# A change to a kernel

A Trainium2 kernel in raw Bass. Each change is traced through the code before it is run; then its result is given, and at the end why.

## The inputs

From the reference program:

~~~python
D_MODEL = 1024
BATCH = 1
SEQ = 256
DEPTH = 2
CHUNK = 64
Q_BLOCK = 128
NORM_EPS = 1e-6
NEG_INF = -1e30
N_EVEN = (DEPTH + 1) // 2
N_ODD = DEPTH // 2
RWKV_HEAD_DIM = 64
RWKV_WIDTH = D_MODEL // 2
RWKV_HEADS = RWKV_WIDTH // RWKV_HEAD_DIM
DECAY_LORA = 64
ICLR_LORA = 64
GATE_LORA = 160
RWKV_GN_EPS = 1e-5 * RWKV_HEAD_DIM
RWKV_SPLITS = (RWKV_WIDTH, 2 * RWKV_WIDTH, 3 * RWKV_WIDTH,
               3 * RWKV_WIDTH + DECAY_LORA, 3 * RWKV_WIDTH + DECAY_LORA + ICLR_LORA)
RWKV_COLS = 3 * RWKV_WIDTH + DECAY_LORA + ICLR_LORA + GATE_LORA
S5_WIDTH = D_MODEL - RWKV_WIDTH
S5_GROUP = 16
S5_GROUPS = S5_WIDTH // S5_GROUP
S5_STATE = 64
S5_DT_MIN = 1e-3
S5_DT_MAX = 1e-1
IN_COLS = RWKV_COLS + S5_WIDTH
MIX_WIDTH = RWKV_WIDTH + S5_WIDTH
DIFF_HEAD_DIM = 64
DIFF_V_DIM = 2 * DIFF_HEAD_DIM
DIFF_HEADS = D_MODEL // DIFF_V_DIM
DIFF_WIDTH = DIFF_HEADS * DIFF_V_DIM
MEM_LEN = 256
MEM_HEADS = 4
MEM_HEAD_DIM = D_MODEL // MEM_HEADS
D_FF = 2816
N_EXPERTS = 8
TOP_K = 2
def setup_inputs(seed=0):
    out = dict(first_inputs(seed))
    for name, value in second_inputs(seed + 1).items():
        if name != "x":
            out[name + "_2"] = value
    return out
def setup_inputs(seed=0):
    import zlib
    import numpy as np
    out = dict(_drawn_inputs(seed))
    spreads = {}
    factors = {'norm_xattn': 4.277,
     'norm_mem': 3.4,
     'xa_q_gain': 3.645,
     'xa_k_gain': 3.684,
     'rw_k_k': 7.463,
     's5_lam_re': 200.0,
     's5_b_glu': 2.719,
     'da_lam_q1': 25.817,
     'q_norm_2': 3.664,
     'conv_b_2': 5.832,
     'da_q_gain': 4.366,
     'da_k_gain': 4.727,
     'da_lam_k2': 4.632,
     'da_sub_gain': 4.121,
     'moe_b_router': 16.68}
    for name, (base, spread) in spreads.items():
        noise = np.random.default_rng([zlib.crc32(name.encode()), seed]).standard_normal(out[name].shape)
        drawn = base * np.exp(spread * noise) if base else spread * noise
        out[name] = jnp.asarray(drawn.astype(out[name].dtype))
    for name, factor in factors.items():
        out[name] = (out[name] * factor).astype(out[name].dtype)
    return out
~~~

## The kernel

This version passes the check below. Parts that the changes do not touch are left out, as marked.

~~~python
from contextlib import ExitStack
import numpy as np
import concourse.bass as bass
from concourse import mybir
F32 = mybir.dt.float32
F32R = mybir.dt.float32r
ALU = mybir.AluOpType
ACT = mybir.ActivationFunctionType
AX_X = mybir.AxisListType.X
P = 128
T = 256
TT = T // P
D = 1024
# ... lines 14 to 20 left out
N_EXPERTS = 8
D_FE = 3584
# ... lines 23 to 53 left out
    half = np.arange(64)
# ... lines 55 to 60 left out
    half = 16
# ... lines 62 to 80 left out
        self.sem, self.base, self.total = sem, 0, 0
# ... lines 82 to 84 left out
    def at(self, n):
        return self.base + n
class Chunk:
    def __init__(self, slot, use, src, dst, pos):
        self.slot, self.use, self.src, self.dst, self.pos = slot, use, src, dst, pos
        self.release = None
def build(nc, ins, out, stop):
    with ExitStack() as ctx:
# ... lines 93 to 95 left out
        def sig(name):
            if name not in signals:
                signals[name] = Signal(ctx.enter_context(nc.semaphore(name)))
            return signals[name]
# ... lines 100 to 105 left out
        ident = sb("ident", P)
# ... lines 107 to 112 left out
        both = ctx.enter_context(nc.psum_tensor("bank01", [P, 2, 512], F32))
        bank = [both[:, 0], both[:, 1]]
# ... lines 115 to 130 left out
        def take_parts(name, *shape):
            used[0] += -used[0] % APART
            start = used[0]
            take(*shape)
            return nc.alloc_sbuf_tensor_at(name, [P, *shape], F32R, offset=scratch_at + 4 * start)
# ... lines 136 to 190 left out
        def stay_on(pe, b, count):
            for _ in range(count):
                pe.matmul(bank[b][:, 0:P], ones[:], ones[:], start=True, stop=True)
        COLS = {}
        loads = []
        at = [0]
# ... lines 197 to 230 left out
        at[0] = 2 * P
# ... lines 232 to 261 left out
        class Weights:
# ... lines 263 to 267 left out
            def add(self, chunks):
                first = len(self.chunks)
# ... lines 270 to 328 left out
        def wide_rows(pe, c, half, banks, x, between=None):
# ... lines 330 to 404 left out
        def out_and_carry(c0, ready, gain, plain=False, early=None, begun=None, last_square=True):
            rebase()
            marks, first = [], tile_no[0]
            if begun:
                first = begun[0]
# ... lines 410 to 436 left out
            def _(act):
                for n in range(DT):
                    act.wait_ge(evicted.sem, first + n + 1)
# ... lines 440 to 473 left out
        def attend(items, last, on=None, meanwhile=None, left=None):
# ... lines 475 to 543 left out
            def _(dve):
                for i in range(N + 4 + tail):
# ... lines 546 to 578 left out
                    if on is None and 4 <= i < N + 4:
# ... lines 580 to 584 left out
                        dve.tensor_tensor(dst[1], src, dst[0].bitcast(F32), ALU.subtract).then_inc(stored.sem, stored.tick())
# ... lines 586 to 634 left out
        def cross_attention(l, plan_, memory=None):
# ... lines 636 to 655 left out
            first, marks = tile_no[0], []
# ... lines 657 to 703 left out
            def _(act):
# ... lines 705 to 714 left out
                for n in range(N):
# ... lines 716 to 719 left out
                    if n < 2 * G:
                        act.wait_ge(evicted.sem, first + n + 1)
# ... lines 722 to 731 left out
                if memory:
                    roots(3)
                    act.wait_ge(evicted.sem, first + N + 1)
# ... lines 735 to 792 left out
        def up_and_down(xp, acts, c0, free, ready, after=None, wide=False, begin=None, emptied=None,
                        by_token=None, halves_from=None):
            acts_lo = sig("acts_lo")
# ... lines 796 to 815 left out
            def _(pe):
# ... lines 817 to 839 left out
                for d in range(FT // 2):
                    c = c0 + FT + d
                    weights.need(pe, c)
                    pe.wait_ge(acts_lo.sem, acts_lo.at(2 * d + 2))
# ... lines 844 to 883 left out
        def round_act(act, i, prod, acts):
            act.wait_ge(sig("multiplied").sem, sig("multiplied").at(i + 1))
            act.activation(acts[:, 0, i], prod[:, i % 2], ACT.Copy).then_inc(sig("acts_hi").sem, sig("acts_hi").tick())
        def rest_of_act(pool, i, prod, acts):
            acts_hi, acts_lo = sig("acts_hi"), sig("acts_lo")
            pool.wait_ge(acts_hi.sem, acts_hi.at(i + 1))
            pool.tensor_tensor(acts[:, 1, i], prod[:, i % 2], acts[:, 0, i].bitcast(F32), ALU.subtract)\
                .then_inc(acts_lo.sem, acts_lo.tick())
# ... lines 892 to 897 left out
        def swiglu(plan_, gain_next):
# ... lines 899 to 904 left out
            scaled, gated, widened, multiplied = sig("gate_scaled"), sig("gated"), sig("gate_widened"), sig("multiplied")
            acts_hi, acts_lo = sig("acts_hi"), sig("acts_lo")
# ... lines 907 to 913 left out
            def _(act):
# ... lines 915 to 918 left out
                for n in range(NT + 2):
                    i = 2 * (n // 4) + n % 2
                    if n < NT and n % 4 < 2:
# ... lines 922 to 924 left out
                        act.activation(sg[:, i % 2], gs[:, i % 2], ACT.Silu).then_inc(gated.sem, gated.tick())
# ... lines 926 to 932 left out
            def _(pool):
                for i in range(0, FT, 2):
                    for j in (i, i + 1):
                        pool.wait_ge(gated.sem, gated.at(j + 1))
                        if j >= 2:
                            pool.wait_ge(multiplied.sem, multiplied.at(j - 1))
# ... lines 939 to 943 left out
            def _(dve):
                dve.wait_ge(x_rooted.sem, x_rooted.at(1))
                for n in range(NT):
                    i = 2 * (n // 4) + n % 2
                    dve.wait_ge(tiles_done.sem, marks[n])
                    if n % 4 < 2:
                        if i >= 2:
                            dve.wait_ge(gated.sem, gated.at(i - 1))
# ... lines 952 to 956 left out
                    else:
                        if i >= 2:
                            dve.wait_ge(acts_lo.sem, acts_lo.at(i - 1))
# ... lines 960 to 963 left out
                        dve.tensor_tensor(prod[:, i % 2], src, sgr[:, i % 2], ALU.mult)\
                           .then_inc(multiplied.sem, multiplied.tick())
# ... lines 966 to 975 left out
        def diff_mixer(plan_):
# ... lines 977 to 987 left out
            ready, first, marks = x_ready(), tile_no[0], []
# ... lines 989 to 1028 left out
            def _(act):
                root_x(act, rows=True, load=True)
                for n in range(N):
# ... lines 1032 to 1036 left out
                    if n < 2 * DT:
                        if n == 4:
                            act.wait_ge(summed.sem, summed.at(1))
                        act.wait_ge(evicted.sem, first + n + 1)
# ... lines 1041 to 1218 left out
        def add_y(y, root, post, after, src=None):
# ... lines 1220 to 1271 left out
        def hybrid_chunks(l):
            w = ins["w_in_2"][l]
            def of(*starts):
                first = None
                for a in starts:
                    n = weights.add(col_chunks(w, (a, a + 256)))
                    first = n if first is None else first
# ... lines 1279 to 1289 left out
        def hybrid(l, plan_, wide):
# ... lines 1291 to 1330 left out
            c_, f_, a_ = plan_["c"], plan_["f"], plan_["a"]
# ... lines 1332 to 1341 left out
            first, ready, marks = tile_no[0], x_ready(), {}
# ... lines 1343 to 1680 left out
        def conv_ffn(l, plan_, gain, x_first):
# ... lines 1682 to 1691 left out
            based, convolved, gelu, multiplied = (sig(n) for n in ("based", "convolved", "gelu", "multiplied"))
            scaled, normed = sig("y_scaled"), sig("normed")
            acts_hi, acts_lo = sig("acts_hi"), sig("acts_lo")
# ... lines 1695 to 1721 left out
            def _(act):
                root_x(act)
                weights.upper(act, c0 + SPLITS + 2)
                for n in range(NT + 2):
                    i = 2 * (n // 4) + n % 2
                    if n < NT:
# ... lines 1728 to 1740 left out
                        if n % 4 >= 2:
                            act.wait_ge(convolved.sem, convolved.at(n - 1))
                            if i >= 2:
                                act.wait_ge(multiplied.sem, multiplied.at(i - 1))
# ... lines 1745 to 1767 left out
            def _(dve):
# ... lines 1769 to 1771 left out
                for n in range(NT + 1):
# ... lines 1773 to 1793 left out
                    if n >= 3 and (n - 3) % 4 < 2:
# ... lines 1795 to 1798 left out
                        if i >= 2:
                            dve.wait_ge(acts_lo.sem, acts_lo.at(i - 1))
                        dve.tensor_tensor(prod[:, i % 2], gl[:, i % 2], u[:, 2 + q], ALU.mult)\
                           .then_inc(multiplied.sem, multiplied.tick())
# ... lines 1803 to 1991 left out
        def front(y, k0, v0, mixed):
# ... lines 1993 to 2042 left out
            first, second, late = ([c_ for c_ in pieces if c_[0] // P in ns] for ns in ((0,), (1,), (2, 3, 4)))
# ... lines 2044 to 2061 left out
            def _(pool):
                pool.memset(tables, 0.0).then_inc(cleared.sem, cleared.tick())
                pool.memset(ones[:], 1.0).then_inc(cleared.sem, cleared.tick())
                for c_, v_ in ((EPS_COL, EPS), (ZERO_COL, 0.0), (GN_COL, 1e-5 * 64), (RS_COL, 9 * LN2), (ONE_COL, 1.0)):
                    pool.memset(misc[:, c_:c_ + 1], v_).then_inc(cleared.sem, cleared.tick())
# ... lines 2067 to 2087 left out
            def _(act):
                act.dma_start(mrow, ins["mem"][0].rearrange("(t p) d -> p t d", p=P)).then_inc(memory_in.sem, memory_in.tick(16))
                act.dma_start(ident[:], ins["c_ident"]).then_inc(consts_in.sem, consts_in.tick(16))
# ... lines 2091 to 2123 left out
            def _(pe):
# ... lines 2125 to 2133 left out
                pe.transpose(bank[2][:, 0:P], tables[:, 0], ident[:]).then_inc(turned.sem, turned.tick())
# ... lines 2135 to 2358 left out
            def _(dve):
                def o(i_):
                    ordered(dve, dve_own, i_)
                def table_rows(m, g0, g1, a_, b_):
                    gs = slice(g0, g1)
# ... lines 2364 to 2367 left out
                    o(dve.tensor_tensor(cosw[:, gs, m:2 * m], a_, b_, ALU.subtract))
# ... lines 2369 to 2409 left out
                o(dve.tensor_tensor(c_i, c_i, t0, ALU.subtract))
                o(dve.tensor_tensor(c_i, c_i, k1, ALU.mult))
                cr, ci = (v_[:, :, None].to_broadcast([P, S, 16]) for v_ in (c_r, c_i))
                for dst, (x1, x2, op) in enumerate(((0, 1, ALU.subtract), (1, 0, ALU.add))):
# ... lines 2414 to 2438 left out
                for p in range(S // 2):
# ... lines 2440 to 2451 left out
                    o(dve.tensor_tensor(pa[:, :, 1], pa[:, :, 1], pb[:, :, 0], ALU.subtract))
# ... lines 2453 to 2471 left out
        def rwkv(y, v0, mixed, late, plan_):
# ... lines 2473 to 2488 left out
            glu_made, gated, v_made, reset_in = sig("glu_made"), sig("glu_gated"), sig("v_made"), sig("rw_resets")
# ... lines 2490 to 2497 left out
            blended, floored, summed_up, cut = sig("rw_blended"), sig("floored"), sig("rw_summed"), sig("rw_cut")
            raised_e, mixed_rk, turned, copied = sig("rw_exps"), sig("rw_rk"), sig("turned"), sig("copied")
            factors, curved = sig("rw_factors"), sig("gated")
            left, cleared, centering = sig("rw_banks_left"), sig("rw_cleared"), sig("rw_centered")
            lower, upper = slice(0, 64), slice(64, P)
# ... lines 2503 to 2507 left out
            def _(pe):
# ... lines 2509 to 2514 left out
                def raise_(part):
                    for j in range(4):
                        n = 4 * part + j
                        b = bank[raise_bank(n)][:, 0:T]
                        cs = slice(j * P, (j + 1) * P)
# ... lines 2520 to 2534 left out
                def factor_turns():
                    for i, src in enumerate((kf, bf)):
                        pe.wait_ge(factors.sem, factors.at(i + 1))
                        for j in range(4):
                            mm = pe.transpose(bank[2 + i][:, j * P:(j + 1) * P], src[:, j, 0:P], ident[:])
# ... lines 2540 to 2547 left out
                    pe.wait_ge(squared.sem, squared.at(2 * u_ + 2))
                    for q in range(2):
                        mm = pe.matmul(bank[4 + u_][:, q * T:(q + 1) * T], half_ones[:], sq[:, 2 * u_ + q], start=True, stop=True)
                    mm.then_inc(summed.sem, summed.tick())
                memory_values(1)
# ... lines 2553 to 2558 stand in the diff
                    pe.wait_ge(mixed_rk.sem, mixed_rk.at(2 * u_ + 2))
                    for q in range(2):
                        mm = pe.matmul(bank[6 + u_][:, q * T:(q + 1) * T], half_ones[:], prev[:, 2 * u_ + q], start=True, stop=True)
                    mm.then_inc(summed_up.sem, summed_up.tick())
                need(pe, glu[0][0])
                pe.wait_ge(floored.sem, floored.at(2))
# ... lines 2565 to 2572 left out
            def _(act):
# ... lines 2574 to 2589 left out
                for u in range(2):
                    act.wait_ge(floored.sem, floored.at(u + 1))
# ... lines 2592 to 2613 left out
                for n in range(4):
                    act.wait_ge(glu_made.sem, glu_made.at(n // 2 * 2 + 2))
                    act.activation(sg[:, n], bank[4 + n // 2][:, n % 2 * T:(n % 2 + 1) * T], ACT.Sigmoid,
                                   bias=colv("s5_b_glu", 1, n)).then_inc(gated.sem, gated.tick())
            @block.vector
            def _(dve):
                def o(i_):
                    ordered(dve, dve_own, i_)
                dve.scalar_tensor_tensor(out=center, in0=half_ones[:], scalar=-1.0 / 64, in1=ident[:], op0=ALU.mult, op1=ALU.add)\
# ... lines 2623 to 2629 left out
                dve.tensor_tensor(jc(cen), jc(cum), jc(cum)[:, :, 63:64].to_broadcast([P, 4 * CH, P]), ALU.subtract)\
                   .then_inc(cut.sem, cut.tick())
                dve.wait_ge(cut.sem, cut.at(1))
                dve.tensor_tensor(et, cen, ld, ALU.subtract).then_inc(cut.sem, cut.tick())
                for u in range(2):
                    dve.wait_ge(summed.sem, summed.at(u + 1))
                    dve.tensor_scalar(rstd[:, u], bank[4 + u][:, :], 1e-24, None, ALU.max)\
                       .then_inc(floored.sem, floored.tick())
# ... lines 2638 to 2668 left out
            glu_gated, g_taken = gated.at(4), taken.at(12)
# ... lines 2670 to 2682 left out
            gained, y_hi, y_lo, gates_in = sig("rw_gained"), sig("parts_hi"), sig("parts_lo"), sig("floored")
# ... lines 2684 to 2695 left out
            def rows_of_head(hd):
                return slice(64 * (hd % 2), 64 * (hd % 2) + 64)
# ... lines 2698 to 2716 left out
            def _(pe):
                def made_products(n):
                    i, cc, jj = n // 4, n % 4 // 2, n % 2
                    src = (bf, kf)[i]
                    for x in range(2):
                        j, s = 2 * jj + x, cc * P
                        for q in range(2):
                            rows = slice(64 * q, 64 * q + 64)
                            pe.matmul(made_in(n, q)[lower, x], src[rows, j, s:s + 64], kr[rows, j, cc], start=True, stop=True)
                        for q in range(2):
                            rows = slice(64 * q, 64 * q + 64)
# ... lines 2728 to 2735 left out
                def first_turn(gr):
                    pe.wait_ge(gated.sem, glu_gated)
# ... lines 2738 to 2792 left out
                for hd in range(H):
                    pe.matmul(drive(hd), br[:, H + hd, 0], vt[:, 1, hd * 64:hd * 64 + 64], start=hd < 2, stop=False,
                              skip_group_check=True)
# ... lines 2796 to 2812 left out
                for hd in range(H):
                    j, s, rows = hd // 2, slice(hd * 64, hd * 64 + 64), rows_of_head(hd)
                    pe.matmul(bank[2][rows, j * 64:j * 64 + 64], kct[:, s], vt[:, 0, s], start=j == 0, stop=False,
                              skip_group_check=True)
                pe.wait_ge(u_ready.sem, u_ready.at(1))
                for hd in range(H):
                    j, s, rows = hd // 2, slice(hd * 64, hd * 64 + 64), rows_of_head(hd)
                    mm = pe.matmul(bank[2][rows, j * 64:j * 64 + 64], bct[:, s], wu[:, 0, 1, s], start=False, stop=j == 3,
                                   skip_group_check=True)
                mm.then_inc(s_made.sem, s_made.tick())
                def values_out(cc):
                    for hd in range(H):
                        j, s, rows = hd // 2, slice(hd * 64, hd * 64 + 64), rows_of_head(hd)
                        pe.matmul(bank[cc][rows, j * P:(j + 1) * P], vt[:, cc, s], br[:, cc * H + hd, 1], start=j == 0, stop=False,
                                  skip_group_check=True)
# ... lines 2828 to 2860 left out
                for hd in range(H):
                    mm = pe.matmul(drive(hd), kr[rows_of_head(hd), hd // 2, 1, 0], state[rows_of_head(hd), hd // 2],
                                   start=False, stop=hd >= H - 2, skip_group_check=True)
                    if hd >= H - 2:
                        mm.then_inc(w_made.sem, w_made.tick())
                for hd in range(H):
                    j, rows = hd // 2, rows_of_head(hd)
                    pe.matmul(bank[1][rows, j * P:(j + 1) * P], state[rows, j], kr[rows, j, 1, 1], start=False, stop=False,
                              skip_group_check=True)
                head_sums(0)
                pe.wait_ge(w_ready.sem, w_ready.at(2))
                for hd in range(H):
                    s = slice(hd * 64, hd * 64 + 64)
# ... lines 2874 to 2894 left out
            def _(dve):
                def o(i_):
                    ordered(dve, dve_own, i_)
                def normed(cc, j0, j1):
                    ts, js = slice(cc * P, (cc + 1) * P), slice(j0, j1)
# ... lines 2900 to 2928 left out
                for n in range(LV * NG + 1):
# ... lines 2930 to 2935 left out
                    if n >= 1:
# ... lines 2937 to 2940 left out
                        dve.tensor_tensor(pp[:, k_ % 2], unit[:, None, :].to_broadcast([P, 4, 64]),
                                          four(bank[k_ % 2][:, 0:T]), ALU.subtract).then_inc(p_ready.sem, p_ready.tick())
# ... lines 2943 to 2945 left out
                    if n % 4 == 1 and n < 16:
                        dve.wait_ge(gated.sem, glu_gated)
# ... lines 2948 to 2958 left out
                dve.tensor_tensor(y_parts[1][:, 1], gu, y_parts[1][:, 0].bitcast(F32), ALU.subtract)\
# ... lines 2960 to 2978 left out
                for u in range(2):
                    dve.wait_ge(y_hi.sem, y_hi.at(u + 2))
                    dve.tensor_tensor(y_parts[0][:, 1, 2 * u:2 * u + 2], ya[:, 2 * u:2 * u + 2],
                                      y_parts[0][:, 0, 2 * u:2 * u + 2].bitcast(F32), ALU.subtract)\
# ... lines 2983 to 2985 left out
            def _(act):
# ... lines 2987 to 2990 left out
                def roots(cc):
                    ts = slice(cc * P, (cc + 1) * P)
# ... lines 2993 to 3008 left out
                for k_ in range(LV * NG):
                    lv, gr = divmod(k_, NG)
                    act.wait_ge(q_made.sem, q_made.at(k_ + 1))
                    part = lower if lv == LV - 1 else slice(0, P)
                    act.activation(xx[part, 4 * gr:4 * gr + 4], four(bank[2 + k_ % 2][part, 0:T]), ACT.Copy)
                    done = four(bank[4 + k_ % 2][:, 0:T])
                    if lv < LV - 1:
                        act.activation(xt[:, 4 * gr:4 * gr + 4], done, ACT.Copy).then_inc(x_ready.sem, x_ready.tick())
                        if lv == 1 and gr % 2:
                            part = slice(gr // 2 * H, gr // 2 * H + H)
# ... lines 3019 to 3057 left out
            pairs_and_carry(made, obank, lambda n: colv("norm_xattn", 1, n), [c0 + b + SPLITS for b in range(4)])
        def moe(c0, o_ready, gain, gain_next):
            release(0)
            E = N_EXPERTS
# ... lines 3062 to 3068 stand in the diff
            pick, gates, place, scaled_gates = (take(TT, E) for _ in range(4))
            choice, share = take(TT, 2, 2), take(2, 2)
            count, crowd = take(E), take(E)
            top = take(8, TT)
            routing = used[0]
            x, row_l = x_plain, take(E)
            wr, by_expert, pick_expert, restart = take(DT, 32), take(T), take(E), take(TT, E)
            assert used[0] <= NORM_AT
            consts_in, cleared, gathered_rows = sig("consts_in"), sig("cleared"), sig("rows_in")
            def tables(act):
                act.wait_ge(cleared.sem, cleared.total)
                for dst, name in ((wr[:, :, 0:E], "router_view"), (row_b[0:1], "moe_b_router"), (before, "c_before"), (slots, "c_slots")):
# ... lines 3081 to 3097 left out
            def rest_of_rows(dve, n):
                half, t = divmod(n, 2)
                c_ = slice(half * 512, (half + 1) * 512)
                dve.wait_ge(copied.sem, copied.at(n + 1))
                dve.tensor_tensor(xt_parts[1][:, t, c_], bank[(free + n) % 4][:, :], xt_parts[0][:, t, c_].bitcast(F32), ALU.subtract)\
                   .then_inc(rested.sem, rested.tick())
            @block.tensor
            def _(pe):
                def turns(n):
                    half, t = divmod(n, 2)
                    for m in range(4):
                        mm = pe.transpose(bank[(free + n) % 4][:, m * P:(m + 1) * P], x[:, 4 * half + m, t * P:(t + 1) * P],
                                          ident[:])
                    mm.then_inc(turned.sem, turned.tick())
                pe.wait_ge(consts_in.sem, consts_in.total)
                pe.matmul(bank[6][:, 0:E], ones[0:1, :], row_b[0:1, :], start=True, stop=True)
# ... lines 3114 to 3128 left out
                for t in range(TT):
                    mm = pe.matmul(bank[5][:, t * E:(t + 1) * E], by_expert[:, t * P:(t + 1) * P], pick_expert, start=True,
# ... lines 3131 to 3134 left out
                stay_on(pe, 4, 8)
                pe.wait_ge(chosen.sem, chosen.at(1))
                picks = pick.rearrange("p t e -> p (t e)")
                pe.matmul(bank[7][:, 0:TT * E], before, picks, start=True, stop=False, skip_group_check=True)
                pe.matmul(bank[7][:, E:TT * E], ones[:], pick[:, 0], start=False, stop=True, skip_group_check=True)\
                  .then_inc(placed.sem, placed.tick())
                for t in range(TT):
                    mm = pe.matmul(bank[6][:, 0:E], ones[:], pick[:, t], start=t == 0, stop=t == TT - 1)
# ... lines 3143 to 3155 left out
            def _(dve):
                def o(i_):
                    ordered(dve, dve_own, i_)
                def wide(v_):
                    return v_[:, :, None].to_broadcast([P, TT, E])
                def first_of(hit, src, dst):
                    o(dve.tensor_tensor(eq, src, wide(hit), ALU.is_equal))
# ... lines 3163 to 3169 stand in the diff
                o(dve.tensor_reduce(pick_expert, ident[:].rearrange("p (q e) -> p e q", q=4)[:, 0:E], AX_X, ALU.add))
                rest_of_rows(dve, 0)
                dve.wait_ge(routed.sem, routed.at(1))
                dve.tensor_copy(by_expert, bank[4][:, 0:T]).then_inc(gathered_rows.sem, gathered_rows.tick())
                o(dve.tensor_copy(row_l, bank[6][:, 0:E]))
# ... lines 3175 to 3177 left out
                for t in range(TT):
                    o(dve.scalar_tensor_tensor(out=lg[:, t], in0=bank[5][:, t * E:(t + 1) * E], scalar=x_col[:, 2 * t:2 * t + 1],
# ... lines 3180 to 3186 left out
                dve.tensor_tensor(top[:, 2], top[:, 1], top[:, 0], ALU.subtract).then_inc(chosen.sem, chosen.tick())
# ... lines 3188 to 3193 left out
                dve.tensor_copy(place, bank[7][:, 0:TT * E].rearrange("p (t e) -> p t e", t=TT))\
                   .then_inc(counted.sem, counted.tick())
            def rest_of_gates(dve):
                rows_root = x_col[:, 0:4].rearrange("p (t two) -> p t two", two=2)[:, :, 0:1]
                ordered(dve, dve_own, dve.tensor_tensor(two, two, top[:, 6, :, None].to_broadcast([P, TT, E]), ALU.mult))
                ordered(dve, dve_own, dve.tensor_tensor(gates, gates, two, ALU.add))
                ordered(dve, dve_own, dve.tensor_tensor(scaled_gates, gates, rows_root.to_broadcast([P, TT, E]), ALU.mult))
# ... lines 3201 to 3203 left out
            to_slot = take_parts("to_slot", TT, T)
# ... lines 3205 to 3207 left out
            from_slot = take_parts("from_slot", T)
# ... lines 3209 to 3214 left out
            ye_parts = take_parts("ye_parts", 2, D)
# ... lines 3216 to 3219 left out
            xg_parts = [take_parts("xg_hi", DT, T),
                        nc.alloc_sbuf_tensor_at("xg_lo", [P, DT, T], F32R, offset=ring_at + 4 * ROUND * CHUNK)]
            acts_parts = take_parts("acts_parts", 2, ET, P)
# ... lines 3223 to 3226 left out
            weight_hi = take_parts("weight_hi", AHEAD, CHUNK)
            weight_lo = take_parts("weight_lo", AHEAD, CHUNK)
# ... lines 3229 to 3234 left out
            NB = D_FE // 512
# ... lines 3236 to 3239 left out
            for k in range(0, ET, 2):
                srcs.append(lambda e, k=k: wd[:, e, k:k + 2, :])
            NC = len(srcs)
            UP = 4 * NB
# ... lines 3244 to 3251 stand in the diff
                sig(n) for n in ("moe_gated", "moe_multiplied", "moe_acts_turned", "moe_acts_hi", "moe_acts_lo", "moe_y_copied",
                                 "moe_back", "moe_added"))
            g_ready, g_gathered, g_fetched, g_gate_in, g_gate_out, g_gated, g_multiplied, g_done, g_y_out, g_back, g_added = (
                sig("any_" + n) for n in ("ready", "gathered", "fetched", "gate_turned", "gate_copied", "gated", "multiplied",
                                          "done", "y_copied", "back", "added"))
# ... lines 3257 to 3263 stand in the diff
            def loads(sp, last):
                for n in range(E * NC):
                    e, m = divmod(n, NC)
                    if n >= ROUND:
                        sp.wait_ge(weights_lo.sem, free_base + n - ROUND + 1)
# ... lines 3269 to 3271 left out
                for m in range(NC - ROUND, NC):
                    last[m % ROUND] = (weights_lo.sem, free_base + (E - 1) * NC + m + 1)
                last[ROUND] = (weights_lo.sem, free_base + E * NC)
            plan.append(loads)
            for s_ in range(ROUND):
                slot_use[s_] += E * per_slot
# ... lines 3278 to 3283 left out
            y_half, y_last, h_back = sig("moe_y_half"), sig("moe_y_last"), sig("moe_h_back")
# ... lines 3285 to 3289 left out
            def lower_ahead(dve, n):
                dve.wait_ge(weights.rounded.sem, n + 1)
                hi, lo = weights.home(n)
                dve.tensor_tensor(lo, ring[:, weights.chunks[n].slot], hi.bitcast(F32), ALU.subtract)\
                   .then_inc(weights.rest.sem, 1)
            def carry_rest(dve, n):
                dve.wait_ge(x_hi.sem, carried[0] + n + 1)
                dve.scalar_tensor_tensor(out=x_parts[:, 1, n], in0=h[:, n], scalar=gain_next(n),
                                         in1=x_parts[:, 0, n].bitcast(F32), op0=ALU.mult, op1=ALU.subtract)\
                   .then_inc(x_lo.sem, 1)
            def wait(eng, s_, e, n):
                eng.wait_ge(s_.sem, e * per[s_] + (s_.base + n))
# ... lines 3302 to 3308 left out
            def experts(eng, body):
                for e in range(E):
                    body(e, e % 2, e == 0, e == E - 1)
            def make_slots(dve, pair):
# ... lines 3313 to 3317 left out
                i_.then_inc(one_hot.sem, 1)
                if pair == 0:
                    dve.wait_ge(placed.sem, placed.at(2))
                    dve.tensor_scalar(count, bank[6][:, 0:E], float(CROWD), None, ALU.is_gt)\
# ... lines 3322 to 3333 left out
                i_.then_inc(one_hot.sem, 1)
# ... lines 3335 to 3345 left out
            def expert_products(pe, e):
                wait(pe, g_ready, e, 1)
                for m in range(DT):
                    if m >= 4:
                        wait(pe, g_fetched, e, m - 3)
                    for t in range(TT):
                        for c_ in range(2):
                            mm = pe.matmul(bank[4 + m % 4][:, 0:T], xt_parts[c_][:, t, m * P:(m + 1) * P].bitcast(F32),
                                           scaled_slot[:, t], start=t == 0 and c_ == 0, stop=t == TT - 1 and c_ == 1)
                    mm.then_inc(g_gathered.sem, 1)
                wait(pe, g_fetched, e, DT)
                for s_ in range(TT):
                    for t in range(TT):
                        mm = pe.transpose(bank[4][:, s_ * T + t * P:s_ * T + (t + 1) * P],
                                          to_token[:, t, s_ * P:(s_ + 1) * P], ident[:])
# ... lines 3361 to 3412 left out
            def expert_gates(dve, e):
                all_slots(dve, e)
                for i in range(ET):
# ... lines 3416 to 3419 left out
                    if i % 4 == 3:
                        dve.sem_inc(weights_lo.sem, 4)
                for i in range(ET // 2):
                    wait(dve, g_done, e, 2 * ET + i + 1)
                    dve.sem_inc(weights_lo.sem, 1)
# ... lines 3425 to 3434 left out
            def gather(pe, c_, banks, counts_read=False):
                for b in range(4):
                    if counts_read and banks[b] == 6:
                        pe.wait_ge(counted.sem, counted.at(2))
                    for q in range(2):
                        m = 2 * b + q
                        for t in range(TT):
                            mm = pe.matmul(bank[banks[b]][:, q * T:(q + 1) * T], xt_parts[c_][:, t, m * P:(m + 1) * P],
# ... lines 3443 to 3460 left out
            def upper(act, e, m, odd, next_=0):
                chunk_in(act, e, m, next_)
                act.activation(weight_hi[:, slot(m, odd + next_)], ring[:, m % ROUND], ACT.Copy).then_inc(weights_hi.sem, 1)
            def to_tokens(pe, b, dst):
                for q in range(2):
                    for c_ in range(2):
# ... lines 3467 to 3477 stand in the diff
                    wait(pe, multiplied, e, i + 1)
                    if i == 1:
                        wait(pe, gate_out, e, 1)
                    if i >= 2:
                        wait(pe, acts_lo, e, i - 1)
                    for q in range(4):
                        mm = pe.transpose(bank[6 + i % 2][:, q * P:(q + 1) * P], prod[:, i % 2, q * P:(q + 1) * P], ident[:])
                    mm.then_inc(acts_turned.sem, 1)
                def body(e, odd, first, last):
                    pair_wait(pe, tokens_lo, e // 2, 4)
                    pair_wait(pe, fetched, e // 2, 4)
                    for b in range(NB):
                        for which in range(2):
                            if b >= 2 and which == 0:
                                wait(pe, multiplied, e, b - 1)
                            for half in range(2):
                                m = 4 * b + 2 * which + half
                                wait(pe, weights_lo, e, m + 1)
                                w = tops(m, odd)
                                for kk in range(4):
                                    k = 4 * half + kk
# ... lines 3499 to 3506 stand in the diff
                                to_tokens(pe, g_, bank[(6, 7, 4, 5)[g_]][:, :])
                        if b == 1:
                            if not first:
                                wait(pe, added, e, 0)
                            pair_wait(pe, fetched, e // 2, 5)
                            for t in range(TT):
                                mm = pe.transpose(bank[7][:, t * P:(t + 1) * P], to_slot[:, t, odd * P:(odd + 1) * P].bitcast(F32), ident[:])
# ... lines 3514 to 3516 left out
                    for i in range(ET // 2):
# ... lines 3518 to 3520 left out
                        wait(pe, weights_lo, e, m + 1)
                        wait(pe, acts_lo, e, i // 2 + 1)
                        w = tops(m, odd)
                        ending = last and i == ET // 2 - 1
                        for half, kk in (((0, 0), (0, 1), (1, 0), (1, 1)) if ending else ((0, 0), (1, 0), (0, 1), (1, 1))):
                            k = 2 * i + kk
                            mm = three(pe, bank[4 + half][:, :], [acts_parts[:, c_, k] for c_ in range(2)],
# ... lines 3528 to 3531 left out
                        if i == 0:
                            turn(e, NB - 1)
                        if i == 4 and odd and not last:
                            pair_wait(pe, one_hot, e // 2 + 1, 1)
                            wait(pe, acts_lo, e, NB - 1)
                            gather(pe, 0, FREE)
                            pair_wait(pe, one_hot, e // 2 + 1, 2)
# ... lines 3539 to 3543 left out
                for b in range(4):
                    pe.wait_ge(y_last.sem, y_last.base + b // 2 + 1)
                    to_tokens(pe, b, bank[(6, 7, 4, 5)[b]][:, :])
                return leaving[0]
            def act_fast(act):
                for b in range(4):
# ... lines 3550 to 3560 stand in the diff
                def body(e, odd, first, last):
                    for m in range(NC):
                        if m == NC - 1 and last:
                            act.wait_ge(y_half.sem, y_half.base + 1)
                            act.activation(ye_parts[:, 0, 0:512], bank[4][:, :], ACT.Copy).then_inc(y_out.sem, 1)
                        wait(act, done, e, m + 1)
                        if m < UP and m % 4 == 1:
                            b = m // 4
                            if b >= 2:
                                wait(act, multiplied, e, b - 1)
                            if b == 0:
# ... lines 3572 to 3579 stand in the diff
                            upper(act, e, m + AHEAD - NC, odd, 1)
                        if m == NC - 1:
                            for half in range(0 if not last else 1, 2):
                                act.activation(ye_parts[:, 0, half * 512:(half + 1) * 512], bank[4 + half][:, :], ACT.Copy)\
                                   .then_inc(y_out.sem, 1)
# ... lines 3585 to 3589 left out
                        if m in turned_:
                            j = turned_[m]
                            wait(act, acts_turned, e, j + 1)
                            act.activation(acts_parts[:, 0, 4 * j:4 * j + 4],
                                           bank[6 + j % 2][:, :].rearrange("p (a b) -> p a b", b=P), ACT.Copy)\
                               .then_inc(acts_hi.sem, 1)
# ... lines 3596 to 3602 left out
            def dve_fast(dve):
                def lower(e, m, odd, next_=0):
                    wait(dve, weights_hi, e, m + 1 + next_ * NC)
                    at_ = slot(m, odd + next_)
                    dve.tensor_tensor(weight_lo[:, at_], ring[:, m % ROUND], weight_hi[:, at_].bitcast(F32), ALU.subtract)\
                       .then_inc(weights_lo.sem, 1)
                def tokens_rest(pair, bs, banks):
                    for b in bs:
                        pair_wait(dve, gathered, pair, (5 if pair else 4) + b + 1)
                        dve.tensor_copy(xg_parts[1][:, 2 * b:2 * b + 2], bank[banks[b]][:, :].rearrange("p (a b) -> p a b", a=2))\
                           .then_inc(tokens_lo.sem, 1)
                def add_back(e, g_, src, n, told=added):
# ... lines 3615 to 3625 stand in the diff
                            wait(dve, gated, e, b + 1)
                            if b >= 2:
                                wait(dve, acts_turned, e, b - 1)
                            dve.scalar_tensor_tensor(out=prod[:, b % 2], in0=bank[(2 * b + 1) % 4][:, :], scalar=share[:, odd, 0:1],
                                                     in1=sg[:, b % 2], op0=ALU.mult, op1=ALU.mult)\
                               .then_inc(multiplied.sem, 1)
                        if m in (4, 5) and not first:
# ... lines 3633 to 3643 left out
                        if m in turned_:
                            j = turned_[m]
                            wait(dve, acts_hi, e, j + 1)
                            dve.tensor_tensor(acts_parts[:, 1, 4 * j:4 * j + 4],
                                              bank[6 + j % 2][:, :].rearrange("p (a b) -> p a b", b=P),
                                              acts_parts[:, 0, 4 * j:4 * j + 4].bitcast(F32), ALU.subtract)\
                               .then_inc(acts_lo.sem, 1)
                        if last and m in (UP + 10, UP + 11):
                            lower_ahead(dve, ahead + m - UP - 10)
# ... lines 3653 to 3663 stand in the diff
                        carry_rest(dve, 2 * b - 2)
                        carry_rest(dve, 2 * b - 1)
                for n in (DT - 2, DT - 1):
                    carry_rest(dve, n)
            @block.tensor
            def _(pe):
                stay_on(pe, 4, 4)
                pair_wait(pe, one_hot, 0, 1)
# ... lines 3672 to 3675 left out
                pair_wait(pe, one_hot, 0, 2)
# ... lines 3677 to 3683 left out
                with nc.body("crowded_products", valid_engines=[pe.engine]):
                    pair_wait(pe, fetched, 0, 5)
                    with pe.Fori(0, E) as e:
# ... lines 3687 to 3690 left out
            def _(act):
# ... lines 3692 to 3699 left out
                with act.Else():
                    shares_in(act, 0, 9, FIRST_HI[0])
                    with act.Fori(0, E) as e:
# ... lines 3703 to 3706 left out
            def _(dve):
# ... lines 3708 to 3713 left out
                with dve.Else():
                    dve.wait_ge(weights_hi.sem, weights_hi.base + 2)
                    pair_wait(dve, gathered, 0, 9)
                    with dve.Fori(0, E) as e:
# ... lines 3718 to 3723 left out
            for s_, n in per.items():
                s_.tick(E * n)
            for s_, n in of_pair.items():
                s_.tick(E // 2 * n)
# ... lines 3728 to 3782 left out
def kernel(**inputs):
# ... lines 3784 to 3788 left out
    given += [("c_" + n, np.ascontiguousarray(a)) for n, a in const_arrays().items()]
# ... lines 3790 to 3797 left out
~~~

## The check

Each version is built for the chip and then run in the instruction-level simulator with its race detector on. The run must end, and the outputs must be finite and agree with the reference within bounds. A version can fail by a data race, a semaphore race, a deadlock, NaN or inf, wrong values, a read of memory that it has not written, or a refusal by the build. The simulator fills memory that was never written with NaN and refuses most reads of bytes that still belong to an earlier tile. The race detector takes semaphore waits and drains, with what follows from them, as order. Queue order serves between TensorE's matmuls and transposes, except in the row-tile case below; on another engine it does not order a compute instruction's write after an earlier compute instruction's read, whatever the distance. It also counts as data races, when nothing orders them, two engines on one PSUM bank and 32-partition quadrant, reads included; two matmuls from different row tiles of one tiling mode into one bank and quadrant; and two Pool instructions in which different Q7 cores both read or both write the same 16 partitions, the cores being counted from each operand's start partition. A wait on an engine's compute instruction covers its earlier compute instructions. Most reads of SBUF or PSUM bytes last written under another tensor's name are refused, padding included.

## Change 1, to the kernel above

~~~diff
--- before.py
+++ after.py
@@ -2553,6 +2553,8 @@
                 pe.wait_ge(squashed.sem, squashed.at(2))
                 pe.wait_ge(copied.sem, copied.at(2))
                 raise_(2)
+                pe.wait_ge(floored.sem, floored.at(2))
+                stay_on(pe, 4, 2)
                 pe.wait_ge(taken.sem, taken.at(12))
                 factor_turns()
                 for u_ in range(2):
@@ -3062,7 +3064,6 @@
             mark, xt_at = used[0], used[0]
             xt_parts = [take_parts("xt_hi", TT, D),
                         nc.alloc_sbuf_tensor_at("xt_lo", [P, TT, D], F32R, offset=memn_at)]
-            minus = take_parts("minus", P)
             slots, before = take(T), take(P)
             lg, row_b = take(TT, E), take(E)
             eq, one, two, two_l = (take(TT, E) for _ in range(4))
@@ -3163,7 +3164,6 @@
                     o(dve.tensor_tensor_scan(two_l.rearrange("p t e -> p (t e)"), restart.rearrange("p t e -> p (t e)"),
                                              eq.rearrange("p t e -> p (t e)"), 0.0, ALU.mult, ALU.add))
                     o(dve.scalar_tensor_tensor(out=dst, in0=two_l, scalar=1.0, in1=eq, op0=ALU.is_le, op1=ALU.mult))
-                dve.tensor_scalar(minus[:], ident[:], -1.0, None, ALU.mult)
                 dve.memset(restart[:, 0], 1.0)
                 dve.memset(restart[:, 1:TT, 0:1], 0.0)
                 dve.memset(restart[:, 1:TT, 1:E], 1.0)
@@ -3244,8 +3244,8 @@
             assert NC % ROUND == 0
             per_slot = NC // ROUND
             views = [ring[:, m % ROUND, :].rearrange("p (a b) -> p a b", a=4 if m < UP else 2) for m in range(NC)]
-            one_hot, weights_hi, weights_lo, y_left, y_rest = (
-                sig(n) for n in ("moe_one_hot", "moe_weights_hi", "moe_weights_lo", "moe_y_left", "moe_y_rest"))
+            one_hot, weights_hi, weights_lo, y_rest = (
+                sig(n) for n in ("moe_one_hot", "moe_weights_hi", "moe_weights_lo", "moe_y_rest"))
             gathered, fetched, tokens_lo, gate_in, gate_out, done = (
                 sig(n) for n in ("moe_gathered", "moe_fetched", "moe_tokens_lo", "moe_gate_turned", "moe_gate_copied", "moe_done"))
             gated, multiplied, acts_turned, acts_hi, acts_lo, y_out, back, added = (
@@ -3257,7 +3257,7 @@
             g_one_hot = sig("any_one_hot")
             of_pair = {one_hot: 2, gathered: 9, fetched: 5, tokens_lo: 4}
             per = {weights_hi: NC, weights_lo: NC, gate_in: 1, gate_out: 1, done: NC,
-                   gated: NB, multiplied: NB, acts_turned: NB, acts_hi: NB, acts_lo: NB, y_out: 2, y_left: 2, y_rest: 2,
+                   gated: NB, multiplied: NB, acts_turned: NB, acts_hi: NB, acts_lo: NB, y_out: 2, y_rest: 2,
                    back: 4, added: 4, g_one_hot: 1, g_ready: 1, g_gathered: 8, g_fetched: 8, g_gate_in: 1, g_gate_out: 1, g_gated: ET,
                    g_multiplied: ET, g_done: 2 * ET + ET // 2, g_y_out: 1, g_back: 4, g_added: 4}
             free_base = weights_lo.base
@@ -3467,11 +3467,6 @@
                         mm = pe.matmul(dst[:, q * T:(q + 1) * T], ye_parts[:, c_, (2 * b + q) * P:(2 * b + q + 1) * P],
                                        from_slot[:], start=c_ == 0, stop=c_ == 1)
                 mm.then_inc(back.sem, 1)
-            def leave(pe, e):
-                for half in range(2):
-                    wait(pe, y_out, e, half + 1)
-                    pe.matmul(bank[4 + half][:, :], minus[:], ye_parts[:, 0, half * 512:(half + 1) * 512], start=False,
-                              stop=True, skip_group_check=True).then_inc(y_left.sem, 1)
             def pe_fast(pe):
                 leaving = []
                 def turn(e, i):
@@ -3499,8 +3494,6 @@
                                     mm = three(pe, bank[(2 * b + which) % 4][:, :], [x_[:, k, odd * P:(odd + 1) * P] for x_ in xg_parts],
                                                [v_[:, kk] for v_ in w], k == 0, k == DT - 1)
                                 mm.then_inc(done.sem, 1)
-                            if b == 0 and which == 0 and not first:
-                                leave(pe, e - 1)
                         if b == 0 and not first:
                             wait(pe, y_rest, e - 1, 2)
                             for g_ in range(4):
@@ -3550,11 +3543,6 @@
                     pair_wait(act, gathered, 0, 4 + b + 1)
                     act.activation(xg_parts[1][:, 2 * b:2 * b + 2], bank[FREE[b]][:, :].rearrange("p (a b) -> p a b", a=2), ACT.Copy)\
                        .then_inc(tokens_lo.sem, 1)
-                def rest_of_y(e):
-                    for half in range(2):
-                        wait(act, y_left, e, half + 1)
-                        act.activation(ye_parts[:, 1, half * 512:(half + 1) * 512], bank[4 + half][:, :], ACT.Copy)\
-                           .then_inc(y_rest.sem, 1)
                 for m in range(2, AHEAD):
                     upper(act, 0, m, 0)
                 shares_in(act, 0, 9, FIRST_HI[0])
@@ -3572,8 +3560,6 @@
                                 pair_wait(act, fetched, e // 2, 5)
                             act.activation(sg[:, b % 2], bank[2 * b % 4][:, :], ACT.Silu, scale=share[:, odd, 1:2])\
                                .then_inc(gated.sem, 1)
-                        if m == 2 and not first:
-                            rest_of_y(e - 1)
                         if m + AHEAD < NC:
                             upper(act, e, m + AHEAD, odd)
                         elif not last:
@@ -3615,11 +3601,19 @@
                     wait(dve, back, e, n)
                     dve.tensor_tensor(h[:, 2 * g_:2 * g_ + 2], src.rearrange("p (a b) -> p a b", a=2),
                                       h[:, 2 * g_:2 * g_ + 2], ALU.add).then_inc(told.sem, 1)
+                def rest_of_y(e, told=y_rest):
+                    for half in range(2):
+                        wait(dve, y_out, e, half + 1)
+                        c_ = slice(half * 512, (half + 1) * 512)
+                        dve.tensor_tensor(ye_parts[:, 1, c_], bank[4 + half][:, :], ye_parts[:, 0, c_].bitcast(F32),
+                                          ALU.subtract).then_inc(told.sem, 1)
                 lower(0, 0, 0)
                 for m in range(1, AHEAD):
                     lower(0, m, 0)
                 def body(e, odd, first, last):
                     for m in range(NC):
+                        if m == 0 and not first:
+                            rest_of_y(e - 1)
                         if m < UP and m % 4 == 3:
                             b = m // 4
                             wait(dve, done, e, m + 1)
@@ -3653,11 +3647,7 @@
                         if m in (UP + 9, UP + 10) and odd and not last:
                             tokens_rest(e // 2 + 1, (0, 1) if m == UP + 9 else (2, 3), FREE)
                 experts(dve, body)
-                for half in range(2):
-                    wait(dve, y_out, E - 1, half + 1)
-                    c_ = slice(half * 512, (half + 1) * 512)
-                    dve.tensor_tensor(ye_parts[:, 1, c_], bank[4 + half][:, :], ye_parts[:, 0, c_].bitcast(F32), ALU.subtract)\
-                       .then_inc(y_last.sem, 1)
+                rest_of_y(E - 1, y_last)
                 for b in range(4):
                     add_back(E, b, bank[(6, 7, 4, 5)[b]][:, :], b - 3, h_back)
                     if b:
~~~

### Trace

1. Hunks in order.
- `rwkv` PE stream: a wait `floored.at(2)` and `stay_on(pe, 4, 2)`, two matmuls into bank 4 columns 0:128.
- `moe` allocation: `minus` goes, so later scratch moves down.
- DVE: the `tensor_scalar` that made `minus` goes.
- Signals and `per`: `y_left` goes.
- PE: `leave` and its call go. ACT: `rest_of_y` and its call at m == 2 go.
- DVE: a new `rest_of_y` reads banks 4 and 5 and `ye_parts[:, 0]`, writes `ye_parts[:, 1]`, increments `y_rest`, and runs at m == 0 of e ≥ 1. The tail calls it with `y_last`.

2. Does bank 4 hold anything live at `stay_on(pe, 4, 2)`? PE wrote sums of squares there (`bank[4 + u_]`, `summed`). DVE reads them in `tensor_scalar(rstd[:, u], bank[4 + u][:, :], ...)`, which increments `floored`. At `floored.at(2)` both reads are complete. The next writer shown is the glu work, read by ACT as `bank[4 + n // 2]`, and it stood behind the same `floored.at(2)` wait. `factor_turns` uses banks 2 and 3, and `summed_up` uses 6 and 7. `raise_bank` is left out. If `raise_(2)` used bank 4 it would already have overwritten sums not covered by its two printed waits, so the printed lines do not point there.

3. Can the earlier wait close a cycle? `floored` needs `summed` 1 and 2, issued by PE before `memory_values(1)`, and the `cut` steps. `factor_turns` consumes `factors`, the products `kf` and `bf`, whose DVE work follows the floor. The DVE lines 2623 to 2629 before the floor are not printed. No printed wait needs something PE issues after the new line. `ones` is legal as both operands, as in other `stay_on` calls, and was filled in `front`. The matmuls use start=True, so nothing stale enters.

4. `minus` was 128 words per partition. Without it `slots`, `before`, `lg` and the rest start lower, and `assert used[0] <= NORM_AT` has more room. The handover from earlier scratch users is in left-out lines. Its only printed reader was `leave`, which is gone. The removed instruction carried no increment. The following `memset(restart...)` operations write disjoint elements, and the ordered `tensor_reduce` still follows them.

5. Could DVE at m == 0 wait forever? Take e = 1: `rest_of_y(0)` waits for `y_out` 1 and 2 of expert 0. ACT gives them at m == NC - 1 after `wait(act, done, e, m + 1)`. With D_FE = 3584, NB = 7, UP = 28, ET // 2 = 14 and NC = 42. PE reaches done 42 with weights_lo 42 and acts_lo 7, all issued by DVE before or in its body for e = 0. ACT's `upper` for the next expert precedes that copy; its ring slot depends on lowers from the finished body. PE's first products of e = 1 need AHEAD lowers, issued before m == 0, and later ones follow after `rest_of_y`. No cycle at e = 1; e = 7 is alike, and e = 4 adds the waits of the next pair's gathering, whose `one_hot` comes from DVE's finished body.

6. Are banks 4 and 5 intact until DVE reads them? Gate and up products use `bank[(2 * b + which) % 4]`, banks 0 to 3. FREE is filled while 4 and 5 accumulate, so it cannot be those. The next writes are `to_tokens` for g_ = 2 and 3, after `wait(pe, y_rest, e - 1, 2)`. DVE's read is therefore complete first.

7. Do ACT and DVE collide in a bank? The Trainium skill's PSUM page counts read against read in one bank and quadrant as a collision. ACT's copy of bank 4 completes with `y_out` 1, and DVE reads bank 4 only after it. ACT may then read bank 5, and DVE waits for `y_out` 2 before bank 5. ACT's other printed reads around m = 0 to 2 are banks 0 to 3, so the two engines stay apart.

8. `ye_parts[:, 1]` as a write target: PE read it for expert e - 2 in `to_tokens`. DVE's `add_back` work waits on `back` for that expert during body e - 1, so PE's reads are covered, subject to the unprinted calls beyond m in (4, 5). `ye_parts[:, 0]` is rewritten by ACT only after done of e, and PE passed `y_rest` before that. For the last expert ACT rewrites half 0 after `y_half`, which comes before done 42 but still after PE passed `y_rest`.

9. Does removing ACT's increment remove an order PE used? Formerly `y_rest` proved ACT had passed m = 2, including the silu of b = 0. Bank 0 is rewritten at b = 2 after `multiplied` 1, and DVE issues that after `gated` 1, so this is covered. Bank 6 last held turn 6; the down loop waits `acts_lo` up to 13 // 2 + 1 = 7, covering ACT and DVE. Bank 7 may hold the next pair's share product, since PE waits `acts_lo` NB - 1 before that gathering. ACT reads the shares before m = 1 of the new pair. If that read precedes `y_out` at m = 41, the new chain covers it; only a read issued after it would be exposed. Its place is in left-out lines. DVE takes the same gathering's later products at m = 37 and 38, consistent with a read before 41.

10. Counts: `y_rest` gets 2 × 7 = 14 increments for e = 0 to 6, the same number ACT gave, and the last two go to `y_last`, as before. Its single incrementing engine is now DVE. The default `told=y_rest` is bound when defined, and `y_last` exists by the final call. The `y_left` entry leaves both lists together.

11. Values: the old residual was bank minus hi through a matmul, then a copy. The new one is `bank - hi` by a DVE subtract, one PSUM input and one SBUF input, with a 4-byte SBUF output. This form already served the last expert. The result has the same meaning and no additional rounding product.

12. The riskiest new access is DVE's read of banks 4 and 5 at m == 0. It is closed by `wait(dve, y_out, e, half + 1)` before it and `wait(pe, y_rest, e - 1, 2)` after it. The residual risk is an ACT read of bank 7 in unprinted lines, and `raise_bank`. No fault follows from the printed lines, so the forecast is a pass.

Verdict before the run: it passes the check (chance of passing: 82 in 100).

### Result

The version passed the check. It also gave the right result on a Trainium2 chip.

## Why change 1 passed

A near version failed with a data race:

~~~text
PsumBankConflict: PSUM bank conflict (core 0): Activation READ(bank7) and the earlier PE WRITE(bank7) both use PSUM bank 7, partitions 0-31, and nothing orders them: the earlier instruction is PE instruction #483 and engine Activation is only synchronized with PE instructions through #481.
Prior Instruction I-1361 :  PE Matmult out=[dt.float32@bank7_set:[[512, 128], [1, 128]]] in=[dt.float32@ones_set:[[128, 128], [1, 128]], dt.float32@ones_set:[[128, 128], [1, 128]]] start_tensor_calc=True stop_tensor_calc=True tile_size=(128, 128) tile_position=(0, 0) 
[cut]
~~~

From that version to this one:

~~~diff
--- before.py
+++ after.py
@@ -2554,5 +2554,6 @@
                 pe.wait_ge(copied.sem, copied.at(2))
                 raise_(2)
-                stay_on(pe, 7, 2)
+                pe.wait_ge(floored.sem, floored.at(2))
+                stay_on(pe, 4, 2)
                 pe.wait_ge(taken.sem, taken.at(12))
                 factor_turns()
~~~

The easiest place to break is the pair of extra matmuls that `stay_on` issues in `rwkv`, since they write 128 columns of a bank on all 128 partitions and carry no increment. In the near version `stay_on(pe, 7, 2)` followed `raise_(2)` directly. The message names PE instruction #483, a matmul of `ones` by `ones` into bank 7, against an Activation read of bank 7, with Activation synchronized with PE only through #481. A wait on an earlier PE increment did not cover the later filler. Which activation read the bank is not printed; likely it reads a `raise_` result.

This version puts the filler in bank 4, behind `pe.wait_ge(floored.sem, floored.at(2))`. The earlier printed users of that bank there are the `summed` matmuls, earlier on the same PE queue, and DVE's `tensor_scalar(rstd[:, u], bank[4 + u][:, :], ...)`, whose second increment of `floored` shows both reads done. The next printed reader is ACT's sigmoid, which waits on `glu_made`, tied by its name and bank to the glu products that PE issues after the filler.

The deciding rule comes from the check and the message: two engines on one bank and quadrant need an order, reads included. The Trainium skill's PSUM page states the same collision for hardware. The near version was not run on a chip as far as shown.

The trace in hindsight. The forecast was right. Step 2 decided it: DVE's reads of banks 4 and 5 end before `floored.at(2)`, and the next printed use is the glu work. Step 12 ranked DVE's read of banks 4 and 5 in `moe` as riskiest, while the near version failed at the filler of step 2. Steps 2, 3 and 9 leaned on left-out lines: `raise_bank`, the DVE work behind `factors`, and where ACT reads the shares in bank 7. The pass settles those doubts for the simulator. The recounted figures stand: NC = 28 + 14 = 42, `y_rest` 2 × 7 = 14, and the gathering's lower parts at m = 37 and 38.

To carry over. When filler matmuls are added to a PE stream, check that every earlier read or write of their bank by another engine is ordered before them, and that the next such access is ordered after them, for example by a wait on the increment of a PE matmul issued after the filler rather than before it.
